# A change to a kernel

A Trainium2 kernel in raw Bass for eight cores. Each change is traced through the code before it is run; then its result is given, and at the end why.

## The inputs

From the reference program:

~~~python
D_MODEL = 1024
BATCH = 8
SEQ = 2048
DEPTH = 1
N_HEADS_A = 4
HEAD_QK = 64
HEAD_V = 2 * HEAD_QK
ATTN_WIDTH = N_HEADS_A * HEAD_V
Q_BLOCK = 128
CONV_WIDTH = 512
CONV_KERNEL = 31
Q_COLS = N_HEADS_A * 2 * HEAD_QK
K_COLS = N_HEADS_A * 2 * HEAD_QK
V_COLS = ATTN_WIDTH
GLU_COLS = 2 * CONV_WIDTH
GATE_COLS = 2 * D_MODEL
IN_COLS = Q_COLS + K_COLS + V_COLS + GLU_COLS + GATE_COLS
D_FF = ((8 * D_MODEL + 3 * 256 - 1) // (3 * 256)) * 256
N_BUCKETS = 32
MAX_EXACT = 16
MAX_DISTANCE = 128
EPS = 1e-6
NEG_INF = -1e30
def setup_inputs(seed: int = 0) -> dict:
    key = jax.random.key(seed)
    ks = jax.random.split(key, 24)
    f = jnp.float32
    nrm = lambda k, shape, s: jax.random.normal(k, shape, f) * s
    L, D = DEPTH, D_MODEL
    return {
        'x': nrm(ks[0], (BATCH, SEQ, D), 1.0),
        'c': nrm(ks[1], (BATCH, D), 1.0),
        'w_ada': nrm(ks[2], (L, D, 6 * D), D ** -0.5),
        'b_ada': nrm(ks[3], (L, 6 * D), 0.02),
        'norm1_g': 1.0 + nrm(ks[4], (L, D), 0.02),
        'norm2_g': 1.0 + nrm(ks[5], (L, D), 0.02),
        'final_g': 1.0 + nrm(ks[6], (D,), 0.02),
        'w_in': nrm(ks[7], (L, D, IN_COLS), D ** -0.5),
        'lambda_q1': nrm(ks[8], (L, HEAD_QK), 0.1),
        'lambda_k1': nrm(ks[9], (L, HEAD_QK), 0.1),
        'lambda_q2': nrm(ks[10], (L, HEAD_QK), 0.1),
        'lambda_k2': nrm(ks[11], (L, HEAD_QK), 0.1),
        'rel_bias': nrm(ks[12], (N_BUCKETS, N_HEADS_A), 0.5),
        'attn_sub_g': 1.0 + nrm(ks[13], (L, HEAD_V), 0.02),
        'w_o_attn': nrm(ks[14], (L, ATTN_WIDTH, D), ATTN_WIDTH ** -0.5),
        'conv_w': nrm(ks[15], (L, CONV_KERNEL, CONV_WIDTH), CONV_KERNEL ** -0.5),
        'conv_b': nrm(ks[16], (L, CONV_WIDTH), 0.02),
        'conv_ln_g': 1.0 + nrm(ks[17], (L, CONV_WIDTH), 0.02),
        'conv_ln_b': nrm(ks[18], (L, CONV_WIDTH), 0.02),
        'w_o_conv': nrm(ks[19], (L, CONV_WIDTH, D), CONV_WIDTH ** -0.5),
        'b_o_conv': nrm(ks[20], (L, D), 0.02),
        'w_out': nrm(ks[21], (L, D, D), D ** -0.5),
        'w_ffn_in': nrm(ks[22], (L, D, 2 * D_FF), D ** -0.5),
        'w_ffn_out': nrm(ks[23], (L, D_FF, D), D_FF ** -0.5),
    }
~~~

## The kernel

This version passes the check below. Parts that the changes do not touch are left out, as marked.

~~~python
import math
from contextlib import ExitStack
import numpy as np
import concourse.bass as bass
import concourse.mybir as mybir
from concourse.bass_utils import run_bass_kernel_spmd
F32 = mybir.dt.float32
BF16 = mybir.dt.bfloat16
U8 = mybir.dt.uint8
AF = mybir.ActivationFunctionType
ALU = mybir.AluOpType
AX = mybir.AxisListType
S = 2048
D = 1024
NT = 16
NH = 4
# ... lines 17 to 21 left out
KB = 1024
# ... lines 23 to 25 left out
        self.sem = sem
# ... lines 27 to 30 left out
    def up(self, *point, by=1):
        self.n += by
        self.points[point] = self.n
        return by
    def at(self, *point):
        if self.known is None:
            return 1
        return self.known[self.name][point]
# ... lines 39 to 42 left out
    def wait_ge(self, sig, value):
        if self.met.get(sig.name, 0) < value:
            self.e.wait_ge(sig.sem, value)
            self.met[sig.name] = value
# ... lines 47 to 59 left out
        before = self.out.get(b)
# ... lines 61 to 84 left out
    j = 4 * (q - 8) + k - m + 30
    return np.where((j >= 0) & (j <= 30), j, 31)
# ... lines 87 to 116 stand in the diff
        return nc.dram_tensor(name, list(shape), F32, kind="ExternalInput").ap()
    x_d = din("x", [S, D])
# ... lines 119 to 124 left out
    lam_d = din("lam4", [1, 256])
# ... lines 126 to 140 left out
    with ExitStack() as es:
        mem = es.enter_context(nc.sbuf_tensor("mem", [128, ARENA], U8))
        ps = es.enter_context(nc.psum_tensor("ps", [128, 4096], F32))
        def sig(name):
            sigs[name] = Sig(es.enter_context(nc.semaphore(name)), name, known)
            return sigs[name]
        d_cols, d_c, d_lam, d_fg, d_bias = sig("d_cols"), sig("d_c"), sig("d_lam"), sig("d_fg"), sig("d_bias")
# ... lines 148 to 154 left out
        d_wg = [sig("d_wg%d" % i) for i in range(4)]
        d_woa, d_woc, d_wout = sig("d_woa"), sig("d_woc"), sig("d_wout")
        d_x1 = [sig("d_xr%d" % i) for i in range(16)]
        d_fw = [sig("d_fw%d" % i) for i in range(2)]
# ... lines 159 to 177 stand in the diff
        def at_bank(*group):
            return place[group] if known is None else known["place"][group]
        def V(off, dt, *shape, parts=128):
            n = 1
            for s_ in shape:
                n *= s_
            ap = mem[0:parts, off:off + n * _esize(dt)].bitcast(dt)
            if len(shape) == 2:
                ap = ap.rearrange("p (a b) -> p a b", b=shape[1])
            elif len(shape) == 3:
                ap = ap.rearrange("p (a b c) -> p a b c", b=shape[1], c=shape[2])
            return ap
        def bank(b):
            return ps[:, b * 512:(b + 1) * 512]
# ... lines 192 to 216 left out
        lnhalf = V(alloc(128), F32, 32)
        lams = V(alloc(32), F32, 8)
        neglam = V(alloc(32), F32, 1)
        negb31 = V(alloc(32), F32, 4)
        EB = V(alloc(4 * 256 * 2), BF16, 4, 256)
        gcol = V(alloc(32), F32, 1)
# ... lines 223 to 226 left out
        THF = [V(o_THF + i * 2048, F32, 512) for i in range(2)]
# ... lines 228 to 232 left out
        epi = [[V(alloc(32), F32, 2) for _ in range(6)] for _ in range(3)]
# ... lines 234 to 237 left out
        o_V = alloc(16 * 4 * 130 * 2)
# ... lines 239 to 244 left out
        o_TMP = alloc(20 * KB)
# ... lines 246 to 249 left out
        xs1 = [V(o_UG + i * 2048, BF16, 1024) for i in range(4)]
# ... lines 251 to 258 stand in the diff
        ANv = V(o_AN, BF16, 4, S)
        ACC = V(o_ACC, F32, 16, 512)
        VA = V(o_V, BF16, 16, 4, 130)
# ... lines 262 to 265 left out
        USt = [u.rearrange("p m (t n) -> p t m n", t=4) for u in US]
# ... lines 267 to 280 stand in the diff
        cs1 = V(o_TMP + 16 * KB, F32, 512)
        cs2 = V(o_TMP + 18 * KB, F32, 512)
        YT = V(o_V, BF16, 8, S)
        assert o_V + 32 * KB <= o_PT
        WG = [V(o_WIN + i * 2048, BF16, 8, 128) for i in range(4)]
        WOA = V(o_WIN + 8 * KB, BF16, 4, D)
        WOC = V(o_WB, BF16, 4, D)
        U2 = V(o_PT, BF16, 4, S)
        U2t = V(o_PT, BF16, 4, S).rearrange("p c (m t b r) -> p c t b m r", m=4, t=4, b=4)
# ... lines 290 to 298 stand in the diff
        WOUT = V(o_AN, BF16, 8, D)
# ... lines 300 to 311 left out
        assert o_F + 6144 + 4096 <= ARENA
        def win_parts(st):
            return [st * 128, 512 + st * 128, 1536 + st * 128, 2048 + st * 128]
# ... lines 315 to 324 stand in the diff
            q = Waits(e)
            banks = Banks(place)
            def claim(b, s_, *point):
                before = banks.take(b, s_, *point)
                if before is not None:
                    q.wait_ge(before[0], before[0].at(*before[1]))
# ... lines 331 to 358 left out
            def unit_part(unit, half):
# ... lines 360 to 390 left out
                else:
                    gl = unit[2]
                    w = WB[(4 * st + gl) % 4].rearrange("p (q m) c -> p q (m c)", m=4)
                    for s_ in (range(5) if half == 0 else range(5, 9)):
                        I = e.matmul(bank(b), lhsT=w[:, s_, :], rhs=UG[st % 2][:, gl, s_:s_ + 512],
                                     start=(s_ == 0), stop=(s_ == 8))
                    if half:
                        I.then_inc(pe_conv.sem, pe_conv.up(4 * st + gl))
# ... lines 399 to 405 stand in the diff
                I.then_inc(pe_an.sem, pe_an.up(k))
            def scores(g):
# ... lines 408 to 414 left out
                for kk in range(2):
                    q0 = 128 if p == c and kk else 0
                    for j in range(2):
                        I = e.matmul(sb[:, j, kk * 256:kk * 256 + 256 - q0],
# ... lines 419 to 421 left out
            def values_sum(g):
                h, c, p = STEPS[g]
# ... lines 424 to 431 stand in the diff
                    q.wait_ge(ac_p, ac_p.at(g))
                for j in range(2):
                    for kk in range(2):
                        for s_ in range(2):
# ... lines 436 to 438 left out
                            I = e.matmul(bank(4 + j)[:, s_ * 256:s_ * 256 + 129], lhsT=pt[:, j, c0:c0 + 128],
# ... lines 440 to 460 left out
            def gate_a(it):
                f, m = GA[it]
                ba = banks.ring('ga', f, m)
                claim(ba, ac_gate, 'ga', f, m)
                q.wait_ge(d_wg[f % 4], d_wg[f % 4].at(f))
                for kc in range(8):
                    I = e.matmul(bank(ba), lhsT=WG[f % 4][:, kc, :], rhs=HT[:, kc, m * 512:(m + 1) * 512],
                                 start=(kc == 0), stop=(kc == 7))
                I.then_inc(pe_gate.sem, pe_gate.up('ga', f, m))
            def gt_item(i):
# ... lines 471 to 473 left out
                claim(b, dv_gt, 'bc', i)
                q.wait_ge(dv_gt, dv_gt.at('dg', i))
                q.wait_ge(po_set, po_set.at('ones'))
# ... lines 477 to 491 stand in the diff
                for c in range(4):
# ... lines 493 to 499 stand in the diff
                    q.wait_ge(po_cs, po_cs.at(15))
                    e.matmul(bank(bs), lhsT=blk, rhs=cs1, start=True, stop=True)
                    e.matmul(bank(bq), lhsT=blk, rhs=cs2, start=True, stop=True).then_inc(pe_ln.sem, pe_ln.up())
                if it in GT_AT:
                    gt_item(GT_AT[it])
            def gate_c(it):
                f, m = GA[it]
                bc_ = banks.ring('gc', f, m)
                claim(bc_, ac_gate, 'gc', f, m)
                q.wait_ge(d_wg[f % 4], d_wg[f % 4].at(8 + f))
                for kc in range(8):
# ... lines 511 to 525 stand in the diff
                    I = e.matmul(bank(bv), lhsT=WOC[:, c, f * 128:(f + 1) * 128], rhs=U2t[:, c, m],
                                 start=(c == 0), stop=(c == 3))
                I.then_inc(pe_gate.sem, pe_gate.up('c', f, m))
            def norm2_tr(hf, t):
# ... lines 530 to 534 left out
                q.wait_ge(po_xs, po_xs.at(2, k))
                for kc in range(8):
                    pb = bank_bf(banks.place['tr2', pr, kc // 4]).rearrange("p (a b) -> p a b", b=256)
                    I = e.transpose(out=pb[:, kc % 4, t % 2 * 128:(t % 2 + 1) * 128],
# ... lines 539 to 546 stand in the diff
                    for kc in range(8):
                        I = e.matmul(bank(b), lhsT=YT[:, kc, t * 128:(t + 1) * 128],
# ... lines 549 to 552 left out
            for hf in range(2):
# ... lines 554 to 577 left out
                for nq in range(4):
                    k = hf * 4 + nq
                    q.wait_ge(d_wo[k % 2], d_wo[k % 2].at(k))
                    for t in range(8):
# ... lines 582 to 588 left out
                        if unit % 2 == 1 and nbg:
                            t_ = nbg.pop(0)
# ... lines 591 to 593 left out
        def _(e):
# ... lines 595 to 597 left out
            def square1(t):
                q.wait_ge(d_x[t % 8], d_x[t % 8].at(t))
                if t:
                    q.wait_ge(ac_ss, ac_ss.at(1, t - 1))
                e.activation(out=junk_a, in_=XR[t % 8], func=AF.Square, scale=1.0 / 32,
                             accum_out=ssA[:, t:t + 1]).then_inc(ac_ss.sem, ac_ss.up(1, t))
            def norm1_ev(pr):
                q.wait_ge(pe_tr, pe_tr.at(1, 2 * pr + 1))
                q.wait_ge(dv_set, dv_set.at('A1'))
                pb = bank_bf(at_bank('t1', pr, 0)).rearrange("p (a b) -> p a b", b=256)
                for kc in range(4):
# ... lines 609 to 637 stand in the diff
                        q.wait_ge(pe_glu, pe_glu.at(st, m, 3))
                        if st or m >= 2:
                            q.wait_ge(dv_u, dv_u.at(*((st, m - 2) if m >= 2 else (st - 1, m + 2))))
                        e.activation(out=gluT[m % 2], in_=bank(at_bank(*unit)), func=AF.Tanh,
                                     scale=0.5).then_inc(ac_glu.sem, ac_glu.up(st, m))
                if g < NS:
# ... lines 644 to 646 left out
                    if g >= 4:
# ... lines 648 to 676 stand in the diff
                if it >= 2:
                    q.wait_ge(dv_y, dv_y.at('c', *GA[it - 2]))
# ... lines 679 to 684 left out
                e.activation(out=cvb_ring[it % 2], in_=bank(at_bank('c', f, m)), func=AF.Identity,
                             bias=boc[:, f:f + 1], scale=1.0).then_inc(ac_gate.sem, ac_gate.up('cv', f, m))
            def norm2_sq(hf, t):
                q.wait_ge(dv_x1, dv_x1.at('x', hf * 8 + t))
                q.wait_ge(ac_ss, ac_ss.n)
                e.activation(out=JNK, in_=X1[hf * 8 + t], func=AF.Square, scale=1.0 / 32,
                             accum_out=ssB[:, hf * 8 + t:hf * 8 + t + 1]).then_inc(ac_ss.sem, ac_ss.up(2, hf * 8 + t))
            def norm2_ev(hf, t):
# ... lines 693 to 704 left out
                for kc in range(4):
                    I = e.activation(out=H2T[:, kc, c0:c0 + 256], in_=pb[:, kc, :], func=AF.Identity,
                                     bias=S2t[:, kc:kc + 1], scale=A2[:, kc:kc + 1])
# ... lines 708 to 714 left out
            for hf in range(2):
# ... lines 716 to 728 left out
                for nq in range(4):
                    for t in range(8):
# ... lines 731 to 734 left out
                        e.activation(out=JNC, in_=X1[tg_][:, sl], func=AF.Square, scale=1.0 / 32,
                                     accum_out=ssC[:, tg_, nq:nq + 1]).then_inc(ac_ss.sem, ac_ss.up(3, nq, tg_))
                        unit += 1
                        if unit % 2 == 1 and nbg:
                            t_ = nbg.pop(0)
# ... lines 740 to 744 left out
        def _(e):
            q = Waits(e)
            def step(I):
                I.then_inc(dv_step.sem, dv_step.up())
# ... lines 749 to 755 left out
                            op0=ALU.mult).then_inc(dv_set.sem, dv_set.up('gcol'))
# ... lines 757 to 759 left out
            def norm1_xs(t):
                q.wait_ge(po_rs, po_rs.at(1, t))
                if t >= 4:
                    q.wait_ge(pe_tr, pe_tr.at(1, t - 4))
                e.tensor_scalar(out=xs1[t % 4], in0=XR[t % 8], scalar1=rsA[:, t:t + 1], scalar2=None,
                                op0=ALU.mult).then_inc(dv_xs.sem, dv_xs.up(t))
            def norm1_ev(pr):
                q.wait_ge(pe_tr, pe_tr.at(1, 2 * pr + 1))
                q.wait_ge(dv_set, dv_set.at('A1'))
                pb = bank_bf(at_bank('t1', pr, 1)).rearrange("p (a b) -> p a b", b=256)
                for kc in range(4, 8):
                    I = e.tensor_scalar(out=HT[:, kc, pr * 256:(pr + 1) * 256], in0=pb[:, kc - 4, :],
                                        scalar1=A1[:, kc:kc + 1], scalar2=S1t[:, kc:kc + 1],
                                        op0=ALU.mult, op1=ALU.add)
# ... lines 774 to 792 stand in the diff
                                       op1=ALU.mult, accum_out=ada[:, i:i + 1]).then_inc(dv_ada.sem, dv_ada.up(i))
# ... lines 794 to 798 left out
            step(e.tensor_tensor(out=ada[:, 0:16], in0=ada[:, 0:16], in1=bada[:, 0:16], op=ALU.add))
# ... lines 800 to 820 stand in the diff
                    q.wait_ge(pe_s, pe_s.at(36 * (st - 1) - 1))
                dst = KT[st % 2] if w else QT[st % 2]
                e.tensor_copy(out=dst[:, c * 512:(c + 1) * 512], in_=bank(at_bank('Q', st, w, c))).then_inc(
                    dv_q.sem, dv_q.up(st, w, c))
# ... lines 825 to 835 left out
                e.tensor_scalar(out=ACC[:, g, :], in0=bank(at_bank('C', g // 4, g % 4)), scalar1=convb[:, g:g + 1],
                                scalar2=None, op0=ALU.add).then_inc(dv_conv.sem, dv_conv.up(g))
            def near(g):
# ... lines 839 to 843 left out
                if p == c:
                    e.tensor_tensor(out=pt[:, :, 0:256], in0=pt[:, :, 0:256], in1=ebn, op=ALU.mult)
                    e.tensor_tensor(out=pt[:, :, 256:384], in0=pt[:, :, 256:384], in1=ebn[:, :, 0:128],
                                    op=ALU.mult).then_inc(dv_p.sem, dv_p.up(g))
# ... lines 848 to 862 stand in the diff
                q.wait_ge(dv_step, dv_step.n)
                step(e.scalar_tensor_tensor(out=rho, in0=o1[:, :, 128], scalar=neglam[:, 0:1], in1=r2, op0=ALU.mult,
                                            op1=ALU.mult))
                q.wait_ge(dv_step, dv_step.n)
# ... lines 867 to 881 stand in the diff
                e.tensor_copy(out=ANv[:, h, c * 256:(c + 1) * 256], in_=bank_bf(at_bank('an', k))[:, 0:256]).then_inc(
                    dv_an.sem, dv_an.up(k))
# ... lines 884 to 892 stand in the diff
                    if unit[0] == 'Q':
                        q_ev(*unit[1:])
                    elif unit[0] == 'C':
# ... lines 896 to 900 left out
                if g - 3 in CHUNK_END:
                    combine(CHUNK_END[g - 3])
                if g in ADA2:
# ... lines 904 to 912 stand in the diff
                step(e.tensor_scalar(out=ln_mean, in0=bank(bs), scalar1=1.0 / 512, scalar2=None, op0=ALU.mult))
                q.wait_ge(dv_step, dv_step.n)
                step(e.tensor_tensor(out=ln_rstd, in0=ln_mean, in1=ln_mean, op=ALU.mult))
                q.wait_ge(dv_step, dv_step.n)
# ... lines 917 to 921 left out
            def ln_dve(g):
                q.wait_ge(ac_var, ac_var.at('rstd'))
                if g < 16:
                    if g >= 2:
                        q.wait_ge(ac_ln, ac_ln.at(g - 2))
                    xn = ln_xn[g % 2]
# ... lines 928 to 941 stand in the diff
                    q.wait_ge(dv_ada, dv_ada.at(47))
                    e.tensor_tensor(out=ada[:, 16:48], in0=ada[:, 16:48], in1=bada[:, 16:48],
                                    op=ALU.add).then_inc(dv_ada.sem, dv_ada.up('b'))
# ... lines 945 to 957 left out
            def gt_ev(i):
                dst, scl = (gt1bc, 0.5) if i < 3 else (gt2bc, 1.0)
                q.wait_ge(pe_gt, pe_gt.at(i))
                e.tensor_scalar(out=dst[:, (i - 1) % 2 * 512:((i - 1) % 2 + 1) * 512], in0=bank(at_bank('gt', i)),
                                scalar1=scl, scalar2=None, op0=ALU.mult).then_inc(dv_gt.sem, dv_gt.up('bc', i))
            for it in range(32):
# ... lines 964 to 973 stand in the diff
                if it + 1 in GT_AT:
                    gt_item(GT_AT[it + 1])
                if it in LN_AT:
                    ln_dve(LN_AT[it])
# ... lines 978 to 1065 left out
        def _(e):
# ... lines 1067 to 1077 left out
            def norm1(t):
                q.wait_ge(ac_ss, ac_ss.at(1, t))
                rs(1, t, rsA, tvA, ssA[:, t:t + 1])
# ... lines 1081 to 1106 left out
            def load_stage_w(st):
# ... lines 1108 to 1113 left out
                for i, c0 in enumerate(win_parts(st)):
# ... lines 1115 to 1126 stand in the diff
            q.wait_ge(pe_tr, pe_tr.at(1, 15))
            for i in range(2):
                I = e.memset(UG[i][:, :, 0:8], 0.0)
            I.then_inc(po_set.sem, po_set.up('UG'))
            load_stage_w(1)
            def taps_w(g):
# ... lines 1133 to 1135 left out
                else:
                    q.wait_ge(ac_eb, ac_eb.at(3))
                    q.wait_ge(ac_ss, ac_ss.at(1, 15))
                    q.wait_ge(dv_ada, dv_ada.at(15))
# ... lines 1140 to 1157 stand in the diff
                if g == 0:
                    e.tensor_copy(out=cs1, in_=ACC[:, 0, :])
                    e.tensor_tensor(out=cs2, in0=ACC[:, 0, :], in1=ACC[:, 0, :],
                                    op=ALU.mult).then_inc(po_cs.sem, po_cs.up(0))
# ... lines 1162 to 1167 left out
            def load_wg(k):
                if k < 4:
                    q.wait_ge(pe_glu, pe_glu.at(2, 3, 2))
                else:
# ... lines 1172 to 1181 stand in the diff
                    if unit[0] == 'C':
                        conv_sums(4 * unit[1] + unit[2])
                    elif unit[0] == 'G' and unit[2:] == (3, 2):
                        if unit[1] + 2 < NH:
                            load_stage_w(unit[1] + 2)
# ... lines 1187 to 1194 stand in the diff
                load_wg(k)
            q.wait_ge(pe_gate, pe_gate.at('a', 7, 3))
            e.dma_start(out=WOUT, in_=wout3).then_inc(d_wout.sem, d_wout.up(by=16))
# ... lines 1198 to 1254 left out
        def _(e):
            q = Waits(e)
            e.dma_start(out=cbc, in_=bass.AP(c_d.tensor, 0, [[0, 128], [1, D]])).then_inc(d_c.sem, d_c.up(by=16))
            e.dma_start(out=c_cols, in_=cols_d).then_inc(d_cols.sem, d_cols.up(by=16))
            def load_x(t):
                if t >= 8:
# ... lines 1261 to 1279 stand in the diff
                if i >= 19:
                    q.wait_ge(dv_ada, dv_ada.at(i - 3))
                e.dma_start(out=WADB[i % 3], in_=wada_d[i]).then_inc(d_wb[i % 3].sem, d_wb[i % 3].up(i, by=16))
# ... lines 1283 to 1325 left out
    _, points = program(None)
    nc, _ = program(points)
# ... lines 1328 to 1348 left out
    bias = table[_bias_index()].transpose(0, 2, 1).reshape(128, 4 * 256)
# ... lines 1350 to 1366 left out
~~~

## The check

Each version is built for the chip and then run in the instruction-level simulator with its race detector on. The run must end, and the outputs must be finite and agree with the reference within bounds. A version can fail by a data race, a semaphore race, a deadlock, NaN or inf, wrong values, a read of memory that it has not written, or a refusal by the build. The simulator fills memory that was never written with NaN and refuses most reads of bytes that still belong to an earlier tile. The race detector takes semaphore waits and drains, with what follows from them, as order. Queue order serves between TensorE's matmuls and transposes, except in the row-tile case below; on another engine it does not order a compute instruction's write after an earlier compute instruction's read, whatever the distance. It also counts as data races, when nothing orders them, two engines on one PSUM bank and 32-partition quadrant, reads included; two matmuls from different row tiles of one tiling mode into one bank and quadrant; and two Pool instructions in which different Q7 cores both read or both write the same 16 partitions, the cores being counted from each operand's start partition. A wait on an engine's compute instruction covers its earlier compute instructions. Most reads of SBUF or PSUM bytes last written under another tensor's name are refused, padding included.

## Change 1, to the kernel above

~~~diff
--- before.py
+++ after.py
@@ -87,30 +87,19 @@
 STEPS = [(h, c, p) for h in range(NH) for c in range(8) for p in range(c + 1)]
 NS = len(STEPS)
 CHUNK_END = {g: h * 8 + c for g, (h, c, p) in enumerate(STEPS) if p == c}
-def fill_units(h):
-    u = [('G', h, m, w) for m in range(4) for w in (3, 2)]
-    if h + 1 < NH:
-        u += [('Q', h + 1, w, c) for w in range(2) for c in range(4)]
-    return u + [('C', h, gl) for gl in range(4)]
 def fill_table():
-    at, done = {}, {}
-    for h in range(NH):
-        units = fill_units(h)
-        n = 2 * len(units)
-        for i in range(n):
-            if h + 1 < NH:
-                g = 36 * h + i * 36 // n
-            else:
-                g = 36 * h + (i * 20 // 16 if i < 16 else 28 + i - 16)
-            at.setdefault(g, []).append((units[i // 2], i % 2))
-            if i % 2:
-                done.setdefault(g, []).append(units[i // 2])
-    return at, done
+    glu = lambda h: [('G', h, m, w) for m in range(4) for w in (3, 2)]
+    qk = lambda h: [('Q', h, w, c) for w in range(2) for c in range(4)]
+    conv = lambda h: [('C', h, gl) for gl in range(4)]
+    units = (glu(0) + qk(1) + conv(0) + glu(1) + qk(2) + glu(2) + qk(3) + conv(1) + glu(3) + conv(2) + conv(3))
+    assert 2 * len(units) == NS
+    at = {g: [(units[g // 2], g % 2)] for g in range(NS)}
+    return at, {2 * i + 1: [u] for i, u in enumerate(units)}
 FILL, DONE = fill_table()
-TAIL = {g + 7: k for g, k in CHUNK_END.items()}
-NSLOT = NS + 12
-ADA2 = {4 * i + 3: 16 + i for i in range(32)}
-WB_AT = {36 * h + 2 + 6 * gl: 4 * h + gl for h in range(NH) for gl in range(4)}
+TAIL = {g + 9: k for g, k in CHUNK_END.items()}
+NSLOT = NS + 14
+ADA2 = {36 * (i // 8) + 12 + 3 * (i % 8): 16 + i for i in range(32)}
+WB_AT = {g: i for i, g in enumerate((6, 12, 18, 24, 44, 52, 60, 68, 114, 117, 120, 123, 131, 133, 135, 137))}
 def program(known):
     nc = bass.Bass("TRN2", target_bir_lowering=False)
     def din(name, shape):
@@ -159,19 +148,20 @@
         d_wo = [sig("d_wo%d" % i) for i in range(2)]
         d_out = [sig("d_out%d" % i) for i in range(2)]
         po_set, po_rs, po_step = sig("po_set"), sig("po_rs"), sig("po_step")
-        po_xs, po_wb, po_ant, po_cs = sig("po_xs"), sig("po_wb"), sig("po_ant"), sig("po_cs")
+        po_xs, po_wb, po_pw, po_cs = sig("po_xs"), sig("po_wb"), sig("po_pw"), sig("po_cs")
         pe_gt, pe_tr, pe_v = sig("pe_gt"), sig("pe_tr"), sig("pe_v")
         pe_q, pe_glu, pe_s, pe_av = sig("pe_q"), sig("pe_glu"), sig("pe_s"), sig("pe_av")
         pe_conv, pe_an, pe_ln = sig("pe_conv"), sig("pe_an"), sig("pe_ln")
         pe_gate, pe_wout, pe_ff1, pe_ff2 = sig("pe_gate"), sig("pe_wout"), sig("pe_ff1"), sig("pe_ff2")
         ac_c, ac_ss, ac_ht = sig("ac_c"), sig("ac_ss"), sig("ac_ht")
-        ac_lam, ac_eb, ac_glu, ac_p, ac_o1 = sig("ac_lam"), sig("ac_eb"), sig("ac_glu"), sig("ac_p"), sig("ac_o1")
+        ac_lam, ac_eb, ac_glu, ac_p, ac_o = sig("ac_lam"), sig("ac_eb"), sig("ac_glu"), sig("ac_p"), sig("ac_o")
+        ac_sq = sig("ac_sq")
         ac_ln, ac_var, ac_gate, ac_ff = sig("ac_ln"), sig("ac_var"), sig("ac_gate"), sig("ac_ff")
         dv_step = sig("dv_step")
         dv_c, dv_ada, dv_gt, dv_set, dv_v, dv_ht, dv_xs = (sig("dv_c"), sig("dv_ada"), sig("dv_gt"), sig("dv_set"),
                                                           sig("dv_v"), sig("dv_ht"), sig("dv_xs"))
-        dv_q, dv_u, dv_p, dv_o2, dv_m, dv_an = (sig("dv_q"), sig("dv_u"), sig("dv_p"), sig("dv_o2"), sig("dv_m"),
-                                               sig("dv_an"))
+        dv_q, dv_u, dv_p, dv_d, dv_ant, dv_an = (sig("dv_q"), sig("dv_u"), sig("dv_p"), sig("dv_d"), sig("dv_ant"),
+                                                sig("dv_an"))
         dv_conv, dv_ln, dv_u2, dv_y = sig("dv_conv"), sig("dv_ln"), sig("dv_u2"), sig("dv_y")
         dv_x1, dv_act, dv_x2, dv_out = sig("dv_x1"), sig("dv_act"), sig("dv_x2"), sig("dv_out")
         block = es.enter_context(nc.Block())
@@ -251,8 +241,8 @@
         WADA = ([V(o_ACC + i * 8192, F32, 2, 1024) for i in range(4)] + [V(o_QK + i * 8192, F32, 2, 1024) for i in range(2)]
                 + [V(o_TMP + i * 8192, F32, 2, 1024) for i in range(2)])
         th_c = V(o_V, F32, 1024)
-        lamr = V(o_V + 4096, F32, 256)
-        lamt = V(o_V + 5120, F32, 128)
+        lamr = V(o_TMP + 16 * KB, F32, 256)
+        lamt = V(o_TMP + 17 * KB, F32, 128)
         junk_a = V(o_WB, BF16, 1024)
         junk_d = V(o_WB + 2048, BF16, 1024)
         bias_t = V(o_WB + 4096, F32, 4, 256)
@@ -267,14 +257,8 @@
         UG = [V(o_UG + i * 4160, BF16, 4, 520) for i in range(2)]
         WB = [V(o_WB + i * 2304, BF16, 36, 32) for i in range(4)]
         WIN = [V(o_WIN + i * 8192, BF16, 8, 512) for i in range(2)]
-        t_ = o_TMP
-        o1s, o2s, ant = [], [], []
-        for i in range(3):
-            o1s.append(V(t_, F32, 2, 129))
-            o2s.append(V(t_ + 1056, F32, 2, 129))
-            ant.append(V(t_ + 2112, BF16, 2, 128))
-            t_ += 2624
-        assert t_ <= o_TMP + 8 * KB
+        oS = [V(o_TMP + i * 2080, F32, 4, 129) for i in range(3)]
+        ant = [V(o_TMP + 6240 + i * 512, BF16, 2, 128) for i in range(3)]
         gluT = [V(o_TMP + 8 * KB + i * 2048, F32, 512) for i in range(2)]
         csq = V(o_TMP + 12 * KB, F32, 512)
         junk_2 = V(o_TMP + 14 * KB, BF16, 1024)
@@ -290,9 +274,9 @@
         U2g = [V(o_UG + i * 1024, BF16, 512) for i in range(8)]
         ln_mean, ln_rstd = V(o_TMP, F32, 512), V(o_TMP + 2 * KB, F32, 512)
         ln_xn = [V(o_TMP + (4 + 2 * i) * KB, F32, 512) for i in range(2)]
-        ta_ring = [V(o_TMP + (8 + 2 * i) * KB, F32, 512) for i in range(2)]
+        ta_ring = [V(o_TMP + i * KB, F32, 512) for i in (8, 10, 16)]
         ln_th = [V(o_TMP + (12 + 2 * i) * KB, F32, 512) for i in range(2)]
-        ln_zp = V(o_TMP + 16 * KB, F32, 512)
+        ln_zp = THF
         gdiag = [V(o_TMP + 18 * KB + i * 512, F32, 128) for i in range(4)]
         tg_ring = [V(o_TMP + i * 2048, F32, 512) for i in range(2)]
         cvb_ring = [V(o_TMP + 4 * KB + i * 2048, F32, 512) for i in range(2)]
@@ -315,10 +299,8 @@
         def two_banks(g):
             b = g % 2 * 2
             return ps[:, b * 512:(b + 2) * 512].rearrange("p (j c) -> p j c", c=512)
-        def o_bank(b):
-            return bank(b).rearrange("p (s c) -> p s c", c=256)[:, :, 0:129]
-        LN_AT = {5 + (i * 3) // 2: i for i in range(17)}
-        GT_AT = {6: 0, 8: 1, 10: 2, 12: 3, 14: 4}
+        LN_AT = {8 + i * 4 // 3: i for i in range(18)}
+        GT_AT = {7: 0, 9: 1, 11: 2, 13: 3, 15: 4}
         GA = [(f, m) for f in range(8) for m in range(4)]
         @block.tensor
         def _(e):
@@ -399,7 +381,7 @@
             def attn_tail(k):
                 b = banks.ring('an', k)
                 claim(b, dv_an, k)
-                q.wait_ge(po_ant, po_ant.at(k))
+                q.wait_ge(dv_ant, dv_ant.at(k))
                 pb = bank_bf(b).rearrange("p (a b) -> p a b", b=128)
                 for s_ in range(2):
                     I = e.transpose(out=pb[:, s_, :], in_=ant[k % 3][:, s_, :], identity=ident_b)
@@ -424,8 +406,8 @@
                 k = h * 8 + c
                 pt = PT[g % 4]
                 if p == 0:
-                    claim(4, ac_o1, k)
-                    claim(5, dv_o2, k)
+                    claim(4, ac_o, k)
+                    claim(5, ac_o, k)
                 if p >= c - 1:
                     q.wait_ge(dv_p, dv_p.at(g))
                 else:
@@ -477,15 +459,15 @@
                 for kc in range(4):
                     I = e.matmul(bank(b)[:, kc * 128:(kc + 1) * 128], lhsT=ones_f, rhs=gdiag[kc], start=True, stop=True)
                 I.then_inc(pe_gt.sem, pe_gt.up(i))
-            gate_a(0)
-            gate_a(1)
+            for it in range(4):
+                gate_a(it)
             for k in late_tails:
                 attn_tail(k)
             q.wait_ge(dv_set, dv_set.at('WOA'))
             for it in range(32):
                 f, m = GA[it]
-                if it + 2 < 32:
-                    gate_a(it + 2)
+                if it + 4 < 32:
+                    gate_a(it + 4)
                 bo = banks.ring('a', f, m)
                 claim(bo, dv_y, 'a', f, m)
                 q.wait_ge(dv_an, dv_an.at(NH * 8 - 1))
@@ -493,7 +475,7 @@
                     I = e.matmul(bank(bo), lhsT=WOA[:, c, f * 128:(f + 1) * 128], rhs=ANv[:, c, m * 512:(m + 1) * 512],
                                  start=(c == 0), stop=(c == 3))
                 I.then_inc(pe_gate.sem, pe_gate.up('a', f, m))
-                if it == 2:
+                if it == 5:
                     bs, bq = banks.ring('sum'), banks.ring('sq')
                     claim(bs, dv_ln, 'var')
                     claim(bq, dv_ln, 'var')
@@ -511,15 +493,15 @@
                     I = e.matmul(bank(bc_), lhsT=WG[f % 4][:, kc, :], rhs=HT[:, kc, m * 512:(m + 1) * 512],
                                  start=(kc == 0), stop=(kc == 7))
                 I.then_inc(pe_gate.sem, pe_gate.up('gc', f, m))
-            gate_c(0)
-            gate_c(1)
+            for it in range(4):
+                gate_c(it)
             q.wait_ge(d_woc, d_woc.at())
             for s_ in range(8):
                 q.wait_ge(d_u2[s_], d_u2[s_].at(8 + s_))
             for it in range(32):
                 f, m = GA[it]
-                if it + 2 < 32:
-                    gate_c(it + 2)
+                if it + 4 < 32:
+                    gate_c(it + 4)
                 bv = banks.ring('c', f, m)
                 claim(bv, ac_gate, 'cv', f, m)
                 for c in range(4):
@@ -539,8 +521,8 @@
                                     in_=XSF[t % 2][:, kc * 128:(kc + 1) * 128], identity=ident_b)
                 I.then_inc(pe_tr.sem, pe_tr.up(2, k))
             q.wait_ge(d_wout, d_wout.at())
-            q.wait_ge(dv_y, dv_y.at('c', 7, 3))
             for t in range(NT):
+                q.wait_ge(dv_y, dv_y.at('c', 7, t // 4))
                 for n in range(2):
                     b = banks.ring('wout', t, n)
                     claim(b, dv_x1, 'w', t, n)
@@ -609,29 +591,29 @@
                     I = e.activation(out=HT[:, kc, pr * 256:(pr + 1) * 256], in_=pb[:, kc, :], func=AF.Identity,
                                      bias=S1t[:, kc:kc + 1], scale=A1[:, kc:kc + 1])
                 I.then_inc(ac_ht.sem, ac_ht.up(1, pr))
-            square1(0)
-            square1(1)
-            q.wait_ge(dv_set, dv_set.at('lams'))
-            e.activation(out=lams[:, 2:4], in_=lams[:, 0:2], func=AF.Exp).then_inc(ac_lam.sem, ac_lam.up())
+            for t in range(4):
+                square1(t)
+            for pr in range(8):
+                norm1_ev(pr)
+                if pr < 6:
+                    square1(2 * pr + 4)
+                    square1(2 * pr + 5)
             q.wait_ge(d_bias, d_bias.at())
             q.wait_ge(dv_set, dv_set.at('b31'))
             for h in range(NH):
                 e.activation(out=EB[:, h, :], in_=bias_t[:, h, :], func=AF.Exp,
                              bias=negb31[:, h:h + 1], scale=1.0).then_inc(ac_eb.sem, ac_eb.up(h))
-            square1(2)
-            square1(3)
-            for pr in range(8):
-                if pr < 6:
-                    square1(2 * pr + 4)
-                    square1(2 * pr + 5)
-                norm1_ev(pr)
+            q.wait_ge(dv_set, dv_set.at('lams'))
+            e.activation(out=lams[:, 2:4], in_=lams[:, 0:2], func=AF.Exp).then_inc(ac_lam.sem, ac_lam.up())
             for g in range(NSLOT):
                 if g - 3 in CHUNK_END:
                     k = CHUNK_END[g - 3]
                     q.wait_ge(pe_av, pe_av.at(g - 3))
                     if k >= 3:
-                        q.wait_ge(po_ant, po_ant.at(k - 3))
-                    e.copy(out=o1s[k % 3], in_=o_bank(4)).then_inc(ac_o1.sem, ac_o1.up(k))
+                        q.wait_ge(dv_ant, dv_ant.at(k - 3))
+                        q.wait_ge(ac_sq, ac_sq.at(k - 3))
+                    e.copy(out=oS[k % 3], in_=ps[:, 2048:3072].rearrange("p (s c) -> p s c", c=256)[:, :, 0:129]).then_inc(
+                        ac_o.sem, ac_o.up(k))
                 for unit in DONE.get(g - 1, ()):
                     if unit[0] == 'G' and unit[3] == 3:
                         _, st, m, _w = unit
@@ -648,29 +630,36 @@
                         q.wait_ge(pe_av, pe_av.at(g - 4))
                     e.activation(out=PT[g % 4][:, :, 0:n], in_=two_banks(g)[:, :, 0:n], func=AF.Exp,
                                  scale=0.125).then_inc(ac_p.sem, ac_p.up(g))
+                if g - 4 in CHUNK_END:
+                    k = CHUNK_END[g - 4]
+                    q.wait_ge(dv_d, dv_d.at(k))
+                    for s_ in range(2):
+                        I = e.activation(out=oS[k % 3][:, 2 + s_, 0:128], in_=oS[k % 3][:, s_, 0:128], func=AF.Square,
+                                         accum_out=epi[k % 3][3][:, s_:s_ + 1])
+                    I.then_inc(ac_sq.sem, ac_sq.up(k))
             def ln_act(g):
                 q.wait_ge(dv_ln, dv_ln.at('xn', g))
-                if g:
-                    q.wait_ge(dv_u2, dv_u2.at(g - 1))
+                if g >= 2:
+                    q.wait_ge(dv_u2, dv_u2.at(g - 2))
                 e.activation(out=ln_th[g % 2], in_=ln_xn[g % 2], func=AF.Tanh, bias=lnhalf[:, 16 + g:17 + g],
                              scale=lnhalf[:, g:g + 1])
-                e.activation(out=ln_zp, in_=ln_xn[g % 2], func=AF.Identity, bias=lnhalf[:, 16 + g:17 + g],
+                e.activation(out=ln_zp[g % 2], in_=ln_xn[g % 2], func=AF.Identity, bias=lnhalf[:, 16 + g:17 + g],
                              scale=lnhalf[:, g:g + 1]).then_inc(ac_ln.sem, ac_ln.up(g))
             for it in range(32):
                 f, m = GA[it]
                 q.wait_ge(pe_gate, pe_gate.at('ga', f, m))
-                if it >= 2:
-                    q.wait_ge(dv_y, dv_y.at('a', *GA[it - 2]))
-                e.activation(out=ta_ring[it % 2], in_=bank(at_bank('ga', f, m)), func=AF.Tanh,
+                if it >= 3:
+                    q.wait_ge(dv_y, dv_y.at('a', *GA[it - 3]))
+                e.activation(out=ta_ring[it % 3], in_=bank(at_bank('ga', f, m)), func=AF.Tanh,
                              scale=0.5).then_inc(ac_gate.sem, ac_gate.up('ga', f, m))
-                if it == 3:
+                if it == 7:
                     q.wait_ge(dv_ln, dv_ln.at('var'))
                     e.activation(out=ln_rstd, in_=ln_rstd, func=AF.Ln).then_inc(ac_var.sem, ac_var.up('ln'))
                     q.wait_ge(ac_var, ac_var.at('ln'))
                     e.activation(out=ln_rstd, in_=ln_rstd, func=AF.Exp,
                                  scale=-0.5).then_inc(ac_var.sem, ac_var.up('rstd'))
-                if LN_AT.get(it, 16) < 16:
-                    ln_act(LN_AT[it])
+                if LN_AT.get(it - 1, 16) < 16:
+                    ln_act(LN_AT[it - 1])
             for it in range(32):
                 f, m = GA[it]
                 q.wait_ge(pe_gate, pe_gate.at('gc', f, m))
@@ -774,19 +763,11 @@
                 I.then_inc(dv_ht.sem, dv_ht.up(1, pr))
             def value_ev(t):
                 q.wait_ge(pe_v, pe_v.at(t))
-                q.wait_ge(dv_set, dv_set.at('lams'))
                 e.tensor_copy(out=VA[:, t, :, 0:128],
                               in_=bank(at_bank('v', t)).rearrange("p (h v) -> p h v", v=128)).then_inc(
                     dv_v.sem, dv_v.up(t))
-            q.wait_ge(d_lam, d_lam.at())
-            lam2 = lamr.rearrange("p (a b c) -> p a b c", b=2, c=64)
-            step(e.tensor_tensor(out=lamt.rearrange("p (a c) -> p a c", c=64), in0=lam2[:, :, 0, :],
-                                 in1=lam2[:, :, 1, :], op=ALU.mult))
-            q.wait_ge(dv_step, dv_step.n)
-            e.reduce_sum(out=lams[:, 0:2], in_=lamt.rearrange("p (a c) -> p a c", c=64),
-                         axis=AX.X).then_inc(dv_set.sem, dv_set.up('lams'))
-            norm1_xs(0)
-            norm1_xs(1)
+            for t in range(4):
+                norm1_xs(t)
             def ada_col(i, src, junk):
                 q.wait_ge(dv_ada, dv_ada.n)
                 e.scalar_tensor_tensor(out=junk, in0=src, scalar=0.5, in1=cbc, op0=ALU.mult,
@@ -800,21 +781,23 @@
             q.wait_ge(dv_step, dv_step.n)
             e.scalar_tensor_tensor(out=A1, in0=ada[:, 8:16], scalar=1.0, in1=n1g, op0=ALU.add,
                                    op1=ALU.mult).then_inc(dv_set.sem, dv_set.up('A1'))
-            q.wait_ge(ac_lam, ac_lam.at())
-            step(e.tensor_tensor(out=lams[:, 4:5], in0=lams[:, 3:4], in1=lams[:, 2:3], op=ALU.subtract))
-            q.wait_ge(dv_step, dv_step.n)
-            e.tensor_scalar(out=neglam, in0=lams[:, 4:5], scalar1=-0.2, scalar2=None,
-                            op0=ALU.add).then_inc(dv_set.sem, dv_set.up('lam'))
             for pr in range(8):
-                if pr < 7:
-                    norm1_xs(2 * pr + 2)
-                    norm1_xs(2 * pr + 3)
                 norm1_ev(pr)
+                if pr < 6:
+                    norm1_xs(2 * pr + 4)
+                    norm1_xs(2 * pr + 5)
                 if pr >= 1:
                     value_ev(2 * pr - 2)
                     value_ev(2 * pr - 1)
             value_ev(14)
             value_ev(15)
+            q.wait_ge(d_lam, d_lam.at())
+            lam2 = lamr.rearrange("p (a b c) -> p a b c", b=2, c=64)
+            step(e.tensor_tensor(out=lamt.rearrange("p (a c) -> p a c", c=64), in0=lam2[:, :, 0, :],
+                                 in1=lam2[:, :, 1, :], op=ALU.mult))
+            q.wait_ge(dv_step, dv_step.n)
+            e.reduce_sum(out=lams[:, 0:2], in_=lamt.rearrange("p (a c) -> p a c", c=64),
+                         axis=AX.X).then_inc(dv_set.sem, dv_set.up('lams'))
             def q_ev(st, w, c):
                 q.wait_ge(pe_q, pe_q.at(st, w, c))
                 if st >= 2:
@@ -848,15 +831,13 @@
                 else:
                     e.tensor_tensor(out=pt[:, :, 256:384], in0=pt[:, :, 256:384], in1=ebn[:, :, 128:256],
                                     op=ALU.mult).then_inc(dv_p.sem, dv_p.up(g))
-            def o2_out(k, g):
-                q.wait_ge(pe_av, pe_av.at(g))
-                e.tensor_copy(out=o2s[k % 3], in_=o_bank(5)).then_inc(dv_o2.sem, dv_o2.up(k))
             def combine(k):
-                o1, o2 = o1s[k % 3], o2s[k % 3]
-                r2, rho, ep, ss, mm, _ = epi[k % 3]
-                q.wait_ge(ac_o1, ac_o1.at(k))
-                q.wait_ge(dv_o2, dv_o2.at(k))
+                o1, o2 = oS[k % 3][:, 0:2, :], oS[k % 3][:, 2:4, :]
+                r2, rho, ep = epi[k % 3][0:3]
+                q.wait_ge(ac_o, ac_o.at(k))
                 q.wait_ge(dv_set, dv_set.at('lam'))
+                if k >= 3:
+                    q.wait_ge(po_pw, po_pw.at(k - 3))
                 e.scalar_tensor_tensor(out=ep, in0=o1[:, :, 128], scalar=128 * EPS, in1=o1[:, :, 128], op0=ALU.mult,
                                        op1=ALU.mult)
                 step(e.reciprocal(out=r2, in_=o2[:, :, 128]))
@@ -867,15 +848,15 @@
                 for s_ in range(2):
                     I = e.scalar_tensor_tensor(out=o1[:, s_, 0:128], in0=o2[:, s_, 0:128], scalar=rho[:, s_:s_ + 1],
                                                in1=o1[:, s_, 0:128], op0=ALU.mult, op1=ALU.add)
-                step(I)
-                q.wait_ge(dv_step, dv_step.n)
+                I.then_inc(dv_d.sem, dv_d.up(k))
+            def attn_norm(k):
+                q.wait_ge(po_pw, po_pw.at(k))
+                if k >= 3:
+                    q.wait_ge(pe_an, pe_an.at(k - 3))
                 for s_ in range(2):
-                    I = e.scalar_tensor_tensor(out=o2[:, s_, 0:128], in0=o1[:, s_, 0:128], scalar=1.0,
-                                               in1=o1[:, s_, 0:128], op0=ALU.mult, op1=ALU.mult,
-                                               accum_out=ss[:, s_:s_ + 1])
-                step(I)
-                q.wait_ge(dv_step, dv_step.n)
-                e.tensor_tensor(out=mm, in0=ss, in1=ep, op=ALU.add).then_inc(dv_m.sem, dv_m.up(k))
+                    I = e.tensor_scalar(out=ant[k % 3][:, s_, :], in0=oS[k % 3][:, s_, 0:128],
+                                        scalar1=epi[k % 3][5][:, s_:s_ + 1], scalar2=None, op0=ALU.mult)
+                I.then_inc(dv_ant.sem, dv_ant.up(k))
             def an_ev(k):
                 q.wait_ge(pe_an, pe_an.at(k))
                 h, c = k // 8, k % 8
@@ -884,9 +865,12 @@
             for c in range(4):
                 for w in range(2):
                     q_ev(0, w, c)
+            q.wait_ge(ac_lam, ac_lam.at())
+            step(e.tensor_tensor(out=lams[:, 4:5], in0=lams[:, 3:4], in1=lams[:, 2:3], op=ALU.subtract))
+            q.wait_ge(dv_step, dv_step.n)
+            e.tensor_scalar(out=neglam, in0=lams[:, 4:5], scalar1=-0.2, scalar2=None,
+                            op0=ALU.add).then_inc(dv_set.sem, dv_set.up('lam'))
             for g in range(NSLOT):
-                if g - 3 in CHUNK_END:
-                    o2_out(CHUNK_END[g - 3], g - 3)
                 if g - 1 in TAIL:
                     an_ev(TAIL[g - 1])
                 for unit in DONE.get(g - 1, ()):
@@ -904,9 +888,12 @@
                     i = ADA2[g]
                     q.wait_ge(d_wb[i % 3], d_wb[i % 3].at(i))
                     ada_col(i, WADB[i % 3], junk_2)
-            q.wait_ge(d_woa, d_woa.at())
-            e.tensor_scalar(out=WOA, in0=WOA, scalar1=gcol[:, 0:1], scalar2=None,
-                            op0=ALU.mult).then_inc(dv_set.sem, dv_set.up('WOA'))
+                if g - 7 in CHUNK_END:
+                    attn_norm(CHUNK_END[g - 7])
+                if g == NS:
+                    q.wait_ge(d_woa, d_woa.at())
+                    e.tensor_scalar(out=WOA, in0=WOA, scalar1=gcol[:, 0:1], scalar2=None,
+                                    op0=ALU.mult).then_inc(dv_set.sem, dv_set.up('WOA'))
             def ln_stats():
                 q.wait_ge(pe_ln, pe_ln.at())
                 bs, bq = at_bank('sum'), at_bank('sq')
@@ -928,14 +915,14 @@
                     step(e.tensor_tensor(out=xn, in0=ACC[:, g, :], in1=ln_mean, op=ALU.subtract))
                     q.wait_ge(dv_step, dv_step.n)
                     e.tensor_tensor(out=xn, in0=xn, in1=ln_rstd, op=ALU.mult).then_inc(dv_ln.sem, dv_ln.up('xn', g))
-                if g >= 1:
-                    k = g - 1
+                if g >= 2:
+                    k = g - 2
                     q.wait_ge(ac_ln, ac_ln.at(k))
                     if k >= 8:
                         q.wait_ge(d_u2[k % 8], d_u2[k % 8].at(k - 8))
                     else:
                         q.wait_ge(pe_conv, pe_conv.at(15))
-                    e.scalar_tensor_tensor(out=U2g[k % 8], in0=ln_th[k % 2], scalar=1.0, in1=ln_zp, op0=ALU.add,
+                    e.scalar_tensor_tensor(out=U2g[k % 8], in0=ln_th[k % 2], scalar=1.0, in1=ln_zp[k % 2], op0=ALU.add,
                                            op1=ALU.mult).then_inc(dv_u2.sem, dv_u2.up(k))
             def gt_item(i):
                 if i == 0:
@@ -964,10 +951,10 @@
                 f, m = GA[it]
                 q.wait_ge(ac_gate, ac_gate.at('ga', f, m))
                 q.wait_ge(pe_gate, pe_gate.at('a', f, m))
-                e.scalar_tensor_tensor(out=YT[:, f, m * 512:(m + 1) * 512], in0=ta_ring[it % 2], scalar=1.0,
+                e.scalar_tensor_tensor(out=YT[:, f, m * 512:(m + 1) * 512], in0=ta_ring[it % 3], scalar=1.0,
                                        in1=bank(at_bank('a', f, m)), op0=ALU.add,
                                        op1=ALU.mult).then_inc(dv_y.sem, dv_y.up('a', f, m))
-                if it == 3:
+                if it == 6:
                     ln_stats()
                 if it - 1 in GT_AT and GT_AT[it - 1] >= 1:
                     gt_ev(GT_AT[it - 1])
@@ -1115,12 +1102,11 @@
                     e.dma_start(out=WIN[s_][:, :, i * 128:(i + 1) * 128], in_=win3[:, :, c0:c0 + 128]).then_inc(
                         d_win[s_].sem, d_win[s_].up(st, by=16))
             e.dma_start(out=WIN[1], in_=win3[:, :, 1024:1536]).then_inc(d_win[1].sem, d_win[1].up('v', by=16))
-            norm1(0)
-            norm1(1)
+            for t in range(4):
+                norm1(t)
             q.wait_ge(dv_c, dv_c.at())
-            q.wait_ge(dv_set, dv_set.at('lams'))
             e.memset(VA[:, :, :, 128:130], 1.0).then_inc(po_set.sem, po_set.up('VA'))
-            for t in range(2, NT):
+            for t in range(4, NT):
                 norm1(t)
                 if t == 9:
                     load_stage_w(0)
@@ -1140,18 +1126,15 @@
                 e.tensor_tensor(out=WB[g % 4], in0=taps[:, g, :].unsqueeze(2).broadcast_to([128, 36, 32]),
                                 in1=mask.unsqueeze(1).broadcast_to([128, 36, 32]),
                                 op=ALU.mult).then_inc(po_wb.sem, po_wb.up(g))
-            def attn_norm(k):
-                mm, pw = epi[k % 3][4], epi[k % 3][5]
-                q.wait_ge(dv_m, dv_m.at(k))
+            def attn_power(k):
+                ep, ss, mm, pw = epi[k % 3][2:6]
+                q.wait_ge(ac_sq, ac_sq.at(k))
+                if k >= 3:
+                    q.wait_ge(dv_ant, dv_ant.at(k - 3))
+                e.tensor_tensor(out=mm, in0=ss, in1=ep, op=ALU.add).then_inc(po_step.sem, po_step.up())
+                q.wait_ge(po_step, po_step.n)
                 e.tensor_tensor(out=pw, in0=mm, in1=neghalf.broadcast_to([128, 2]), op=ALU.pow).then_inc(
-                    po_step.sem, po_step.up())
-                q.wait_ge(po_step, po_step.n)
-                if k >= 3:
-                    q.wait_ge(pe_an, pe_an.at(k - 3))
-                for s_ in range(2):
-                    I = e.tensor_scalar(out=ant[k % 3][:, s_, :], in0=o1s[k % 3][:, s_, 0:128],
-                                        scalar1=pw[:, s_:s_ + 1], scalar2=None, op0=ALU.mult)
-                I.then_inc(po_ant.sem, po_ant.up(k))
+                    po_pw.sem, po_pw.up(k))
             def conv_sums(g):
                 q.wait_ge(dv_conv, dv_conv.at(g))
                 q.wait_ge(po_cs, po_cs.n)
@@ -1172,10 +1155,9 @@
                     q.wait_ge(pe_gate, pe_gate.at('ga' if k < 12 else 'gc', (k - 4) % 8, 3))
                 e.dma_start(out=WG[k % 4], in_=win3[:, :, 2560 + k * 128:2560 + (k + 1) * 128]).then_inc(
                     d_wg[k % 4].sem, d_wg[k % 4].up(k, by=16))
-            late_w = {}
             for g in range(NSLOT):
-                if g - 4 in CHUNK_END:
-                    attn_norm(CHUNK_END[g - 4])
+                if g - 5 in CHUNK_END:
+                    attn_power(CHUNK_END[g - 5])
                 if g in WB_AT:
                     taps_w(WB_AT[g])
                 for unit in DONE.get(g - 2, ()):
@@ -1187,8 +1169,8 @@
                         elif unit[1] == 3:
                             q.wait_ge(pe_glu, pe_glu.at(3, 3, 2))
                             e.dma_start(out=WOA, in_=woa3).then_inc(d_woa.sem, d_woa.up(by=16))
-                if g in (112, 114, 116, 118):
-                    load_wg((g - 112) // 2)
+                if g in (92, 94, 96, 98):
+                    load_wg((g - 92) // 2)
             q.wait_ge(pe_conv, pe_conv.at(15))
             e.dma_start(out=WOC, in_=woc3).then_inc(d_woc.sem, d_woc.up(by=16))
             for k in range(4, 12):
@@ -1261,19 +1243,17 @@
                     q.wait_ge(dv_xs, dv_xs.at(t - 8))
                 e.dma_start(out=XR[t % 8], in_=x_d[t * 128:(t + 1) * 128, :]).then_inc(
                     d_x[t % 8].sem, d_x[t % 8].up(t, by=16))
-            load_x(0)
-            e.dma_start(out=lamr, in_=bass.AP(lam_d.tensor, 0, [[0, 128], [1, 256]])).then_inc(
-                d_lam.sem, d_lam.up(by=16))
-            load_x(1)
+            for t in range(4):
+                load_x(t)
             for w in range(8):
                 e.dma_start(out=WADA[w], in_=wada_d[2 * w:2 * w + 2].rearrange("a p k -> p a k")).then_inc(
                     d_wa[w].sem, d_wa[w].up(by=16))
-            load_x(2)
-            load_x(3)
+            for t in range(4, NT):
+                load_x(t)
             e.dma_start(out=bias_t, in_=bias_d.rearrange("p (h q) -> p h q", q=256)).then_inc(
                 d_bias.sem, d_bias.up(by=16))
-            for t in range(4, NT):
-                load_x(t)
+            e.dma_start(out=lamr, in_=bass.AP(lam_d.tensor, 0, [[0, 128], [1, 256]])).then_inc(
+                d_lam.sem, d_lam.up(by=16))
             e.dma_start(out=taps, in_=wsc_d.rearrange("p (g s) -> p g s", s=36)).then_inc(
                 d_taps.sem, d_taps.up(by=16))
             def load_wb(i):
~~~

### Trace

1. Hunks, in order.
- Fill schedule: one half-unit per step. `TAIL` becomes +9, `NSLOT` NS+14; new `ADA2` and `WB_AT`.
- Semaphores: `po_ant`, `ac_o1`, `dv_o2` and `dv_m` go; `po_pw`, `ac_o`, `ac_sq`, `dv_d` and `dv_ant` come.
- `lamr`/`lamt` move to o_TMP+16/17 KB.
- `o1s`/`o2s` become `oS` (4x129 F32, three slots); `ant` sits at o_TMP+6240.
- `ta_ring` has three slots at 8, 10 and 16 KB; `ln_zp = THF`.
- `LN_AT` and `GT_AT` shift.
- PE: tail wait, claims on `ac_o`, gate prefetch of 4, sums at it 5, per-t `dv_y` wait.
- ACT: start order, one `oS` copy, Square, ring of 3, ln delayed.
- DVE: lambda moved, `combine` split, `attn_norm` added, ln lag of 2.
- Pool: norm1 order, `attn_power`, `load_wg` at 92 to 98.
- SP: load order.

2. Fill table. The 72 units take two steps each. glu(0) is 0–15, qk(1) 16–31, conv(0) 32–39, glu(1) 40–55, qk(2) 56–71, glu(2) 72–87, qk(3) 88–103, conv(1) 104–111, glu(3) 112–127, conv(2) 128–135, conv(3) 136–143. Does a Q unit arrive too late or too soon? qk(2) waits `pe_s.at(35)`, head 2 starts at 72; qk(3) waits `pe_s.at(71)`, head 3 starts at 108. UG[0] is refilled only once glu(2) has ended at 87, after conv(0) ended at 39; UG[1] once glu(3) has ended at 127, after conv(1) ended at 111. The order works out.

3. Taps ring of 4. Tap 4 is built at 44, after conv unit 0 (33). Tap 8 at 114 follows unit 4 (105). Taps 12, 13, 14, 15 at 131, 133, 135, 137 follow units 8 to 11, done at 129, 131, 133, 135. They are used from 136, 138, 140 and 142. The guard inside `taps_w` is left out; these slots create no cycle.

4. `load_wg` from slot 92 writes WG over WIN[0]. It waits `pe_glu.at(2, 3, 2)`, step 87; qk(2) ended at 71, and stage 3 uses WIN[1]. Closed by that wait.

5. Startup. DVE `norm1_xs(0..3)` needs `po_rs` 0..3; Pool runs `norm1` 0..3 first, and ACT squares 0..3 first. xs(4) waits `pe_tr.at(1, 0)`. lamr no longer lies under VA, so the removed `lams` waits guarded a conflict that is gone. WADA ends at o_TMP+16 KB, where lamr begins. ACT's lambda Exp waits for DVE `'lams'`, which DVE reaches without `ac_lam`. No cycle appears.

6. Attention epilogue. The ACT copy of chunk k overwrites oS[k%3] after `dv_ant.at(k - 3)` and `ac_sq.at(k - 3)`, covering the DVE and ACT readers. Square waits `dv_d.at(k)`, after `combine` read o2. `attn_power` waits `ac_sq`, and before rewriting mm/pw it waits `dv_ant.at(k - 3)`; ep is guarded by `po_pw.at(k - 3)`. Slots run end+3 (copy, combine), +4 (square), +5 (power), +7 (norm), +9 (tail). The tightest wrap, k=10 (end 41), copies at 44 and needs `dv_ant(7)` from slot 42. It advances. Size: 3·2080 = 6240, plus 1536 = 7776, under 8 KB.

7. `ln_zp = THF`, two F32 rows of 512. What else lies at `o_THF` is left out. ACT rewrites slot g%2 after `dv_u2.at(g - 2)`, which covers the previous reader.

8. `ta_ring = [V(o_TMP + i * KB, F32, 512) for i in (8, 10, 16)]`: what lives at 16 KB? `cs1 = V(o_TMP + 16 * KB, F32, 512)` is unchanged, so ta_ring[2] and cs1 are the same 2048 bytes. Pool's `conv_sums` writes cs1 from g=0 and, by its printed context, completes it with `po_cs` at 15. PE reads it with `e.matmul(bank(bs), lhsT=blk, rhs=cs1, ...)`, now at it == 5. In the old code 16 KB held `ln_zp`, written only after the statistics.

9. When does ACT first write ta_ring[2]? At it=2: `q.wait_ge(pe_gate, pe_gate.at('ga', f, m))` for item 2, with the `dv_y` wait only for `it >= 3`. PE issues gate_a(2) before its loop, three items ahead of the sums and without `po_cs.at(15)`. So ACT's tanh can land in cs1 before PE reads it. Next write: it=5, after `dv_y` of item 2, still with no wait on `pe_ln`. Only at it == 7 does ACT wait on `dv_ln.at('var')`.

10. Is the it=2 write ordered against Pool? The last `conv_sums(15)` runs at Pool slot 145 (unit done at 143, plus 2). ACT's late waits are `ac_o` work, `dv_d(31)` from DVE slot 146, and older `dv_ant`. DVE's newest Pool wait by then is `po_pw(30)`, Pool slot 140. Nothing printed takes ACT past Pool slot 145 unless PE ran attn_tail(31) (slot 152, waiting for `dv_ant(31)`) before the gates. The printed order puts `for k in late_tails: attn_tail(k)` after the four gates. The list itself is built in left-out lines, but a tail at 152 against NS = 144 is evidently late. So an ACT write and Pool reads and writes of cs1 have no order between them. The Trainium skill says the engines are independent and meet only through semaphores.

11. And against PE? A bank claim by a later gate (through `ac_gate`) may put the ACT writes at it=2 and it=5 ahead of the sums matmul. That would remove the PE race and leave tanh values in the mean: deterministically wrong. Without such a claim it is another race. Either way the conv LayerNorm mean is not safe.

12. gdiag at 18 KB overlays cs2, but its first write comes at DVE it=8, after `ln_stats`, which waits `pe_ln`. The `dv_y.at('c', 7, t // 4)` wait covers every YT column block t reads, since DVE writes earlier f first. Gate prefetch of 4 fits the four WG slots.

13. Weighing: the slot at 16 KB is live as cs1 until it 5 and is written by ACT from it 2. The unordered Pool/ACT pair would be met first, as a data race. If a hidden tail ordering closed it, the same overlay would give wrong values. The forecast is a data race on cs1/ta_ring[2].

Verdict before the run: it fails with a data race (chance of passing: 3 in 100).

### Result

The version failed with a data race.

~~~text
RaceCondition: Single-core race (core 0)
WRITE(mem) without proper synchronization with prior op WRITE(mem) which is Pool instruction #187, but this WRITE is only synchronized with Pool instructions through #180.
Prior Instruction I-11880 :  PL TensorTensor out=[dt.float32@mem_set+51808:[[52992, 128], [1, 512]]] in=[dt.float32@mem_set+51808:[[52992, 128], [1, 512]], dt.float32@mem_set+26368:[[52992, 128], [1, 512]]] op=AluOpType.add 
Current Instruction I-8307 : ACT Activation out=[dt.float32@mem_set+51808:[[52992, 128], [1, 512]]] in=[dt.float32@ps_set+512:[[4096, 128], [1, 512]], 0, 0.5, 0] func=ActivationFunctionType.Tanh  update:S[ac_gate]++1
~~~

## Trying a fix

Steps 8 to 10 found it: the message's two outputs at offset 51808 are `cs1`, written by the prior Pool add (#187), and `ta_ring[2]`, written by ACT's Tanh. ACT is synchronized with Pool only through #180. The slot needs bytes dead by then, such as `EB`.

~~~diff
--- before.py
+++ after.py
@@ -209,5 +209,6 @@
         neglam = V(alloc(32), F32, 1)
         negb31 = V(alloc(32), F32, 4)
-        EB = V(alloc(4 * 256 * 2), BF16, 4, 256)
+        o_EB = alloc(4 * 256 * 2)
+        EB = V(o_EB, BF16, 4, 256)
         gcol = V(alloc(32), F32, 1)
         o_rows = alloc(3 * 4096)
@@ -275,5 +276,5 @@
         ln_mean, ln_rstd = V(o_TMP, F32, 512), V(o_TMP + 2 * KB, F32, 512)
         ln_xn = [V(o_TMP + (4 + 2 * i) * KB, F32, 512) for i in range(2)]
-        ta_ring = [V(o_TMP + i * KB, F32, 512) for i in (8, 10, 16)]
+        ta_ring = [V(o, F32, 512) for o in (o_TMP + 8 * KB, o_TMP + 10 * KB, o_EB)]
         ln_th = [V(o_TMP + (12 + 2 * i) * KB, F32, 512) for i in range(2)]
         ln_zp = THF
~~~

`EB` holds exactly 2048 bytes, one slot. Its last printed readers raise `dv_p`; PE waits for `dv_p.at(143)` before the last value sums, and ACT waits for `pe_av.at(143)` before its gates. Later rewrites keep the `dv_y` wait. `cs1` then no longer shares its bytes with `ta_ring[2]`, with no new allocation. The risks are a reader of `EB` in left-out lines and a second fault behind the first, chiefly the unprinted neighbours of `THF`. Chance of passing: 82 in 100.

The patched version passed the check.

The run confirms that moving the third slot onto the bytes of `EB` passes; the patched version was not run on a chip. The patch cures the fault: ACT's tanh no longer lands on `cs1`. It adds no wait and keeps the ring of three, but it ties `EB` to being dead before the gates. That rested on printed readers only; left-out lines could hold others.

## Why change 1 failed

The rule is the checker's: where two engines access the same bytes and at least one of them writes, semaphore waits or drains, with what follows from them, must order the two. Before the change, 16 KB held `ln_zp`, which ACT wrote only after `dv_ln` 'xn'; that follows `ln_stats` and so `pe_ln`, raised by the matmuls that read cs1 and cs2. A chip is exposed too: the Trainium skill calls unsynchronised engine access to one memory a real hazard, and tanh values could replace the sums.

The trace in hindsight. The forecast was right. Steps 8 to 10 decided it, and they hold: the shared slot, the early write with no wait that reaches the sums, and the argument from Pool slots. Step 10's "evidently late" tail order rested on left-out lines; the message shows that no such order covered the pair. Step 7 on `o_THF` stayed open; the patched version passes with `ln_zp = THF`. Step 11's overwrite before PE's read of cs1 was not run by itself; the patched version has it no longer, since slot 2 has left those bytes.

To carry over. When a ring gains a slot in reused scratch memory, find the last writer and reader of those bytes, and check that a wait before the new slot's first write covers both, most of all when prefetch moves that write earlier.
